# A change to a kernel

A Trainium2 kernel in Tile for eight cores. Each change is traced through the code before it is run; then its result is given, and at the end why.

## The inputs

From the reference program:

~~~python
D_MODEL = 1024
BATCH = 1
SEQ = 512
DEPTH = 1
HEAD_DIM = 64
MIX_WIDTH = D_MODEL
GROUP_WIDTH = MIX_WIDTH // 4
CONV_WIDTH = 3
POOL_WINDOWS = (2, 4, 8, 16)
POOL_GROUP = GROUP_WIDTH // len(POOL_WINDOWS)
DSA_HEADS = GROUP_WIDTH // HEAD_DIM
IDX_HEADS = 8
IDX_DIM = 64
DSA_TOPK_MAX = 256
MOBA_HEADS = GROUP_WIDTH // HEAD_DIM
MOBA_BLOCK = 256
MOBA_TOPB_MAX = 3
REL_BUCKETS = 32
REL_MAX_DIST = 128
N_ATTN_HEADS = DSA_HEADS + MOBA_HEADS
D_FF = -(-8 * D_MODEL // (3 * 256)) * 256
PLE_DIM = 256
Q_BLOCK = 128
MOBA_Q_BLOCK = 64
RMS_EPS = 1e-6
SPLIT_SIZES = (GROUP_WIDTH, GROUP_WIDTH, GROUP_WIDTH,
               GROUP_WIDTH,
               GROUP_WIDTH, GROUP_WIDTH, GROUP_WIDTH, IDX_HEADS * IDX_DIM, IDX_DIM, IDX_HEADS,
               GROUP_WIDTH, GROUP_WIDTH, GROUP_WIDTH)
IN_COLS = sum(SPLIT_SIZES)
kernel_name = "hybrid_conv_pool_dsa_moba_trunk"
_drawn_inputs = setup_float32
def setup_float32(seed: int = 0) -> dict:
    key = jax.random.key(0)
    ks = jax.random.split(key, 20)
    f32 = jnp.float32
    def nrm(k, shape, scale):
        return jax.random.normal(k, shape, f32) * scale
    def gain(k, shape):
        return 1.0 + 0.05 * jax.random.normal(k, shape, f32)
    return {
        "x": nrm(ks[0], (BATCH, SEQ, D_MODEL), 1.0),
        "p": nrm(ks[1], (DEPTH, BATCH, SEQ, PLE_DIM), 1.0),
        "rel_bias": nrm(ks[2], (N_ATTN_HEADS, REL_BUCKETS), 0.5),
        "g_mix_pre": gain(ks[3], (DEPTH, D_MODEL)),
        "w_in": nrm(ks[4], (DEPTH, D_MODEL, IN_COLS), D_MODEL ** -0.5),
        "conv_w": nrm(ks[5], (DEPTH, CONV_WIDTH, GROUP_WIDTH), CONV_WIDTH ** -0.5),
        "pool_w": nrm(ks[6], (DEPTH, len(POOL_WINDOWS), POOL_GROUP, POOL_GROUP), POOL_GROUP ** -0.5),
        "pool_scale": gain(ks[7], (DEPTH, GROUP_WIDTH)),
        "w_out": nrm(ks[8], (DEPTH, MIX_WIDTH, D_MODEL), MIX_WIDTH ** -0.5),
        "g_mix_post": gain(ks[9], (DEPTH, D_MODEL)),
        "g_ffn_pre": gain(ks[10], (DEPTH, D_MODEL)),
        "w_gate_up": nrm(ks[11], (DEPTH, D_MODEL, 2 * D_FF), D_MODEL ** -0.5),
        "w_down": nrm(ks[12], (DEPTH, D_FF, D_MODEL), D_FF ** -0.5),
        "g_ffn_post": gain(ks[13], (DEPTH, D_MODEL)),
        "g_ple": gain(ks[14], (DEPTH, D_MODEL)),
        "w_ple_gate": nrm(ks[15], (DEPTH, D_MODEL, D_MODEL), D_MODEL ** -0.5),
        "w_ple_proj": nrm(ks[16], (DEPTH, PLE_DIM, D_MODEL), PLE_DIM ** -0.5),
    }
def setup_float32(seed=0):
    import zlib
    import numpy as np
    out = dict(_drawn_inputs(seed))
    spreads = {}
    factors = {'g_ple': 23.858}
    for name, (base, spread) in spreads.items():
        noise = np.random.default_rng([zlib.crc32(name.encode()), seed]).standard_normal(out[name].shape)
        drawn = base * np.exp(spread * noise) if base else spread * noise
        out[name] = __import__('jax').numpy.asarray(drawn.astype(out[name].dtype))
    for name, factor in factors.items():
        out[name] = (out[name] * factor).astype(out[name].dtype)
    return out
def setup_inputs():
    return {k: jnp.asarray(v).astype(jnp.bfloat16) for k, v in setup_float32(0).items()}
~~~

## The kernel

This version passes the check below. Lines that stand in the diff are not repeated here, as marked.

~~~python
import math
import ml_dtypes
import numpy as np
import concourse.bass as bass
from concourse import mybir
F32 = mybir.dt.float32
BF = mybir.dt.bfloat16
I32 = mybir.dt.int32
ALU = mybir.AluOpType
AF = mybir.ActivationFunctionType
AX = mybir.AxisListType.X
GRP = [list(range(8))]
NEG = -1.0e30
EPS = 1e-6
def input_shard_spec():
    return {}
def _bucket(n):
    n = np.maximum(n, 0)
    nf = np.maximum(n, 1).astype(np.float32)
    large = 16 + (np.log(nf / np.float32(16)) / np.float32(math.log(8.0)) * np.float32(16)).astype(np.int32)
    return np.where(n < 16, n, np.minimum(large, 31))
def _consts():
    bf = ml_dtypes.bfloat16
    c = {}
    i = np.arange(1024)
    d = 511 - i
    oh = np.zeros((33, 1024), np.float32)
    oh[_bucket(d), i] = 1.0
# ... lines 29 to 43 stand in the diff
        for k in range(8):
            t = 64 * k + np.arange(64)
            cm[k, 64 * h:64 * h + 64] = np.where(s[None] <= t[:, None], 1e-30, NEG)
    c["cm"] = cm.reshape(1024, 256).astype(bf)
    ic = np.zeros((8, 128, 2, 64), np.float32)
    for k in range(8):
        t = 64 * k + np.arange(64)
        for g, w in enumerate((2, 4, 8, 16)):
            ic[k, (g % 2) * 64:(g % 2) * 64 + 64, g // 2] = 1.0 / np.minimum(t + 1, w)
    c["ic"] = ic.reshape(1024, 128)
    return c
def kernel(tc, ins, outs):
    nc = tc.nc
    with (
        tc.sbuf_pool(name="sb", bufs=1) as P,
        tc.sbuf_pool(name="wk", bufs=2) as W,
        tc.psum_pool(name="ps", bufs=1) as PS,
        tc.tile_pool(name="dr", bufs=1, space=bass.MemoryType.DRAM) as DR,
        tc.manual_schedule(),
    ):
        _body(tc, nc, ins, outs[0], P, W, PS, DR)
def _body(tc, nc, ins, out, P, W, PS, DR):
    consts = {k: nc.inline_tensor(v, name="k_" + k) for k, v in _consts().items()}
    V, S, G, T = nc.vector, nc.scalar, nc.gpsimd, nc.tensor
# ... lines 68 to 242 stand in the diff
        rl = sb(f"rl{m}", [128, 512])
        if m % 2:
            V.tensor_scalar(out=rl[:], in0=pl[:], scalar1=0.0, scalar2=None, op0=ALU.max)
        else:
            S.activation(out=rl[:], in_=pl[:], func=AF.Relu)
        rls.append(rl)
    for m in range(4):
        for h in range(2):
            T.matmul(psc[64 * h:64 * h + 64, 0:256], lhsT=D[:, m, :], rhs=rls[m][:, 256 * h:256 * h + 256],
                     start=False, stop=m == 3, skip_group_check=True)
# ... lines 253 to 265 stand in the diff
    pown = sb("pown", [64, 256])
    nc.sync.dma_start(out=pown[:], in_=ins["p"][0, 0, bass.ds(pid * 64, 64), :])
    hb = sb("hb", [128, 4, 512])
    bap = bvd[:]
    for h in range(2):
        nc.sync.dma_start(out=hb[64 * h:64 * h + 64],
                          in_=bass.AP(bap.tensor, bap.offset + h * 1024 + 448 - pid * 64,
                                      [[1, 64], [2048, 4], [1, 512]]))
    wo = sb("wo", [128, 8, 1024])
    wod = ins["w_out"][0].rearrange("(k p) f -> p k f", p=128)
    pw = sb("pw", [128, 2, 64])
    for h in range(2):
        G.dma_start(out=pw[64 * h:64 * h + 64], in_=ins["pool_w"][0].rearrange("(j g) c d -> g c j d", g=2)[h])
    wrk = sb("wrk", [128, 256], F32)
    def topk(rounds):
        for r in rounds:
            cur = sc if r == 0 else wrk
            V.max(out=ext[:, 1 + 8 * r:9 + 8 * r], in_=cur[:])
            if r < 15:
                V.match_replace(out=wrk[:], in_to_replace=ext[:, 1 + 8 * r:9 + 8 * r], in_values=cur[:],
                                imm_value=-3.0e38)
    kall = sb("kall", [64, 8, 512])
    qall = sb("qall", [64, 8, 64])
# ... lines 289 to 316 stand in the diff
        cc.wait_inc(cc.sems[3], 16, acquire=[zr[:]])
    for q in range(4):
        d = nc.sync.dma_start(out=wo[:, 2 * q:2 * q + 2], in_=wod[:, 2 * q:2 * q + 2])
        if q == 0:
            after(d, zev)
    wgu = sb("wgu", [128, 2, 8, 352])
    gud = ins["w_gate_up"][0].rearrange("(k p) f -> p k f", p=128)
    for q in range(2):
        for h in range(2):
            nc.sync.dma_start(out=wgu[:, h, 4 * q:4 * q + 4],
                              in_=gud[:, 4 * q:4 * q + 4, bass.ds(pid * 352 + 2816 * h, 352)])
    wdn = sb("wdn", [128, 3, 1024])
# ... lines 329 to 335 stand in the diff
    S.copy(out=gv[:], in_=pvc[:, 0:40])
    def gB(n, a=0, b=8):
        return gv[:, 8 * n + a:8 * n + b].unsqueeze(2).to_broadcast([128, b - a, 64])
    yT = sb("yT", [128, 8, 64])
    def logits(i, p, last):
        a = bank(i, "att")
        T.matmul(a[:], lhsT=J2, rhs=hb[:, p, :], start=True, stop=False, skip_group_check=True)
        for h in range(2):
            T.matmul(a[64 * h:64 * h + 64, :], lhsT=qall[:, 2 * p + h, :], rhs=kall[:, 2 * p + h, :],
                     start=False, stop=last, skip_group_check=True)
        return a
    st = {}
    def soft1(p, a):
        mx = W.tile([128, 1], F32, name="mx")
        V.tensor_reduce(out=mx[:], in_=a[:], axis=AX, op=ALU.max, negate=True)
        pr = W.tile([128, 512], BF, name="pr")
        sm = W.tile([128, 1], F32, name="sm")
        S.activation(out=pr[:], in_=a[:], func=AF.Exp, bias=mx[:], accum_out=sm[:])
        st[p] = pr, sm
    def soft2(p):
        rc = W.tile([128, 1], F32, name="rc")
        V.reciprocal(out=rc[:], in_=st[p][1][:])
# ... lines 358 to 392 stand in the diff
    G.tensor_tensor(out=s4[:, :, 3:80], in0=s2[:, :, 3:80], in1=s2[:, :, 1:78], op=ALU.add)
    s8 = sb("s8", [128, 80], F32)
# ... lines 395 to 407 stand in the diff
        G.tensor_tensor(out=pd[sl, g // 2, :], in0=s[sl, 16:80], in1=ic[sl, g // 2, :], op=ALU.mult)
    pdb = sb("pdb", [128, 2, 64])
    G.tensor_tensor(out=pdb[:], in0=pd[:], in1=zr[:, 6:8, 16:80], op=ALU.subtract)
# ... lines 411 to 417 stand in the diff
            T.matmul(pp[sl, 64 * j:64 * j + 64], lhsT=pw[sl, j, :], rhs=pdb[sl, j, :], start=True, stop=True)
# ... lines 419 to 429 stand in the diff
            T.matmul(pmx[:, 64 * m:64 * m + 64], lhsT=wo[:, kt, 128 * m:128 * m + 128], rhs=yT[:, kt, :],
                     start=start and m == 0, stop=stop, skip_group_check=True)
    for n, kt in enumerate((6, 7, 2, 3, 0, 1)):
        wout(kt, n == 0, False)
    V.tensor_copy(out=bext[0:64, 1:129], in_=ext[64:128, 1:129])
    V.tensor_copy(out=bext[64:128, 1:129], in_=ext[0:64, 1:129])
    mn = sb("mn", [128, 129], F32)
    bx = bext[:]
    V.tensor_tensor(out=mn[:], in0=ext[:], in1=bass.AP(bx.tensor, bx.offset + 128, [list(bx.ap[0]), [-1, 129]]),
                    op=ALU.min)
    thr = sb("thr", [128, 1], F32)
# ... lines 441 to 456 stand in the diff
        S.activation(out=sq[:], in_=src, func=AF.Square)
        pn = bank(i, "pn")
        for m in range(8):
            T.matmul(pn[:, 0:64], lhsT=ones[:], rhs=sq[:, m, :], start=m == 0, stop=m == 7)
        ln = W.tile([128, 64], F32, name="ln")
        S.activation(out=ln[:], in_=pn[:, 0:64], func=AF.Ln, scale=1.0 / 1024, bias=eps[:])
# ... lines 463 to 490 stand in the diff
    for i, (a, b) in enumerate(CH):
        for m in range(3):
            for h in range(2):
                for k in range(a, b):
# ... lines 495 to 516 stand in the diff
    fr = [sb(f"fr{c}", [128, 8, b - a, 64]) for c, (a, b) in enumerate(MC)]
    pfs = bank(6, "pfs")
    with tc.collective(replica_groups=GRP, shared_outs=[f[:] for f in fr], sems=3) as cc:
        pf = {}
        def down(m, kts):
            if m not in pf:
                pf[m] = bank((7, 0, 1, 2, 3, 7, 0, 1)[m], "pf")
            for kt in kts:
                n = NM[kt]
                T.matmul(pf[m][:], lhsT=wdn[0:n, kt, 128 * m:128 * m + 128], rhs=hid[0:n, kt, :], start=kt == 0,
                         stop=kt == 2)
        def fev(m):
            c = [i for i, (a, b) in enumerate(MC) if a <= m < b][0]
            o = fp[c][:, :, m - MC[c][0], :]
            src = pf[m][:].rearrange("p (s f) -> p s f", s=8)
            if m % 2:
                V.tensor_copy(out=o, in_=src)
            else:
                S.copy(out=o, in_=src)
            if m + 1 == MC[c][1]:
                cc.remote_dma_broadcast_einops(fr[c][:], fp[c][:], remote_sem=cc.sems[c],
                                               rearrange="R p S m f -> S p R m f")
        for m in range(5):
            down(m, (0, 1))
        for m in range(5):
            down(m, (2,))
            fev(m)
        for m in range(5, 8):
            down(m, (0, 1, 2))
            fev(m)
        ppo = bank(4, "ppo", BF)
        for k in range(2):
            T.transpose(ppo[:, 64 * k:64 * k + 64], pown[:, 128 * k:128 * k + 128], ident[0:64, 0:64])
        poT = sb("poT", [128, 2, 64])
        S.copy(out=poT[:].rearrange("p k f -> p (k f)"), in_=ppo[:, 0:128])
        ppw = bank(5, "ppw")
        for k in range(2):
            for h in range(2):
                T.matmul(ppw[64 * h:64 * h + 64, :], lhsT=poT[:, k, :], rhs=wpp[:, k, 512 * h:512 * h + 512],
                         start=k == 0, stop=k == 1, skip_group_check=True)
        pwh = sb("pwh", [128, 512])
        S.mul(out=pwh[:], in_=ppw[:], mul=0.5)
        for c, (a, b) in enumerate(MC):
            cc.wait_inc(cc.sems[c], 16, acquire=[fr[c][:]])
# ... lines 561 to 578 stand in the diff
        for c in range(2):
            sl = slice(256 * c, 256 * c + 256)
            pgl = bank(c, "pgl")
# ... lines 582 to 591 stand in the diff
            cc.remote_dma_broadcast_einops(fall[c][:], fin[c][:], remote_sem=cc.sems[c], repeat="R p f -> S p R f")
        for c in range(2):
            cc.wait_inc(cc.sems[c], 16, acquire=[fall[c][:]])
    od = out[0].rearrange("(r p) (h c f) -> c h p r f", p=64, h=2, c=2)
    for c in range(2):
        nc.sync.dma_start(out=od[c, 0], in_=fall[c][0:64])
        nc.scalar.dma_start(out=od[c, 1], in_=fall[c][64:128])
~~~

## The check

Each version is built for the chip and then run in the instruction-level simulator with its race detector on. The run must end, and the outputs must be finite and agree with the reference within bounds. A version can fail by a data race, a semaphore race, a deadlock, NaN or inf, wrong values, a read of memory that it has not written, or a refusal by the build. The simulator fills memory that was never written with NaN and refuses most reads of bytes that still belong to an earlier tile. Tile gives a tile its slot at its first write; tiles of one tag take their slots in the order in which the code first writes them, while other ready work may be reordered; a deadlock over slots is found when the kernel is built.

## Change 1, to the kernel above

~~~diff
--- before.py
+++ after.py
@@ -29,15 +29,12 @@
     oh[:, d < 0] = 0.0
     oh[32, d < 0] = NEG
     c["oh"] = oh.astype(bf)
-    eye = np.eye(128, dtype=np.float32)
     e64 = np.eye(64, dtype=np.float32)
     z = np.zeros((64, 64), np.float32)
     j64 = e64[::-1]
     j2 = np.block([[j64, z], [z, j64]])
-    e0 = np.block([[e64, e64], [z, z]])
-    e1 = np.block([[z, z], [e64, e64]])
-    st = np.concatenate([e64, e64], 0)
-    c["mats"] = np.concatenate([eye, j2, e0, e1, st], 1).astype(bf)
+    ee = np.block([[e64, e64], [e64, e64]])
+    c["mats"] = np.concatenate([j2, ee], 1).astype(bf)
     cm = np.zeros((8, 128, 256), np.float32)
     for h in range(2):
         s = 256 * h + np.arange(256)
@@ -68,175 +65,145 @@
     x, w_in = ins["x"][0], ins["w_in"][0]
     def bank(i, name, dt=F32):
         return PS.tile([128, 512 if dt == F32 else 1024], dt, name=name, tag=f"b{i}")
-    def sb(name, shape, dt=BF):
-        return P.tile(shape, dt, name=name)
+    def sb(name, shape, dt=BF, tag=None):
+        return P.tile(shape, dt, name=name, tag=tag or name)
     def after(dma, inst):
         tc.add_manual_dep(dma.ins, inst.ins.name,
                           mybir.DependencyInfo(mybir.DependencyClass.Sync, mybir.DependencyReason.DATA),
                           reason="hold the load back")
-    mats = sb("mats", [128, 576])
-    S.dma_start(out=mats[:], in_=consts["mats"][:, :])
-    ident, J2, E0, E1, st2 = (mats[:, 0:128], mats[:, 128:256], mats[:, 256:384], mats[:, 384:512], mats[:, 512:576])
     gpr = sb("gpr", [8, 128])
     S.dma_start(out=gpr[:], in_=ins["g_mix_pre"][0].rearrange("(k p) -> k p", p=128))
+    S.preload_act_table_set("natural_log_exp_and_others")
     wkd = w_in.rearrange("(k p) f -> p k f", p=128)
-    wik = sb("wik", [128, 8, 72])
-    S.dma_start(out=wik[:], in_=wkd[:, :, 2304:2376])
-    S.preload_act_table_set("natural_log_exp_and_others")
-    xa = sb("xa", [128, 4, 1024])
+    xa = sb("xa", [128, 4, 1024], tag="big0")
     for j in range(4):
         nc.sync.dma_start(out=xa[:, j, :], in_=x[128 * j:128 * j + 128, :])
+    wik = sb("wik", [128, 8, 72])
+    nc.sync.dma_start(out=wik[:], in_=wkd[:, :, 2304:2376])
+    wiq = sb("wiq", [128, 8, 512], tag="big1")
+    for q in range(4):
+        nc.sync.dma_start(out=wiq[:, 2 * q:2 * q + 2], in_=wkd[:, 2 * q:2 * q + 2, 1792:2304])
     pid = nc.sync.partition_id()
-    xo = sb("xo", [64, 1024])
-    nc.sync.dma_start(out=xo[:], in_=x[bass.ds(pid * 64, 64), :])
-    wiq = sb("wiq", [128, 8, 512])
+    tpid = T.partition_id()
+    own = bass.ds(tpid * 64, 64)
     cm = sb("cm", [128, 256])
     nc.sync.dma_start(out=cm[:], in_=consts["cm"][bass.ds(pid * 128, 128), :])
-    for q in range(2):
-        nc.sync.dma_start(out=wiq[:, 4 * q:4 * q + 4], in_=wkd[:, 4 * q:4 * q + 4, 1792:2304])
     ones = sb("ones", [128, 128])
     G.memset(ones[:], 1.0)
-    zwin = sb("zwin", [128, 8, 80])
-    G.memset(zwin[:, 0, 0:16], 0.0)
-    eps = sb("eps", [128, 1], F32)
-    G.memset(eps[:], EPS)
+    idt = sb("idt", [128, 128])
+    G.affine_select(out=idt[:], in_=ones[:], pattern=[[-1, 128]], compare_op=ALU.is_equal, fill=0.0, base=0,
+                    channel_multiplier=1)
+    ident = idt[:]
+    onesf = sb("onesf", [128, 128], F32)
+    G.memset(onesf[:], 32.0)
     nhalf = sb("nhalf", [128, 1], F32)
     G.memset(nhalf[:], -0.5)
     qs = sb("qs", [128, 1], F32)
     G.memset(qs[:], 1.0)
     G.memset(qs[0:64], 0.125)
+    zwin = sb("zwin", [128, 8, 80])
+    G.memset(zwin[:, 0, 0:16], 0.0)
+    eps = sb("eps", [128, 1], F32)
+    G.memset(eps[:], EPS)
     ext = sb("ext", [128, 129], F32)
     G.memset(ext[:, 0:1], 3.0e38)
     bext = sb("bext", [128, 129], F32)
     G.memset(bext[:, 0:1], 3.0e38)
     relT = sb("relT", [33, 8])
     G.memset(relT[32:33, :], 1.0)
-    relb = sb("relb", [8, 32])
-    G.dma_start(out=relb[:], in_=ins["rel_bias"][:, :])
-    oh = sb("oh", [33, 1024])
-    G.dma_start(out=oh[:], in_=consts["oh"][:, :])
     code = sb("code", [128, 256], I32)
     for h in range(2):
         G.iota(code[64 * h:64 * h + 64, :], pattern=[[-1, 256]], base=511 - 256 * h, channel_multiplier=0)
-    vecs = sb("vecs", [40, 128])
-    for n, g in enumerate(("g_mix_post", "g_ffn_pre", "g_ffn_post", "g_ple")):
-        G.dma_start(out=vecs[8 * n:8 * n + 8], in_=ins[g][0].rearrange("(k p) -> k p", p=128))
-    G.dma_start(out=vecs[32:34], in_=ins["pool_scale"][0].rearrange("(k p) -> k p", p=128))
-    G.dma_start(out=vecs[34:40], in_=ins["conv_w"][0].rearrange("w (k p) -> (w k) p", p=128))
-    warm = bank(7, "warm")
-    for i in range(20):
-        T.matmul(warm[:, 0:128], lhsT=ones[:], rhs=ones[:], start=True, stop=True)
+    def warm(i, n):
+        w = bank(i, "warm")
+        for _ in range(n):
+            T.matmul(w[:, 0:128], lhsT=ones[:], rhs=ones[:], start=True, stop=True)
+    warm(7, 16)
     pg = bank(4, "pg", BF)
     T.transpose(pg[:, 0:8], gpr[:], ident[0:8, 0:8])
     gp = sb("gp", [128, 8], F32)
     V.tensor_copy(out=gp[:], in_=pg[:, 0:8])
-    gp32 = sb("gp32", [128, 8], F32)
-    V.tensor_scalar(out=gp32[:], in0=gp[:], scalar1=32.0, scalar2=None, op0=ALU.mult)
     ss = sb("ss", [128, 4], F32)
     rs = sb("rs", [128, 4], F32)
+    rsx = sb("rsx", [128, 4], F32)
     junk = sb("junk", [128, 1024])
-    junk2 = sb("junk2", [128, 1024])
     xg = sb("xg", [128, 8, 512])
     pik = bank(5, "pik")
-    ik = sb("ik", [128, 512])
-    def sumsq(j):
-        if j % 2:
-            V.scalar_tensor_tensor(out=junk2[:], in0=xa[:, j, :], scalar=1.0, in1=xa[:, j, :], op0=ALU.mult,
-                                   op1=ALU.mult, accum_out=ss[:, j:j + 1])
-        else:
-            S.activation(out=junk[:], in_=xa[:, j, :], func=AF.Square, accum_out=ss[:, j:j + 1])
+    prs = bank(6, "prs")
+    px = []
+    for j in range(4):
+        b = bank(j, f"px{j}", BF)
+        for k in range(8):
+            T.transpose(b[:, 128 * k:128 * k + 128], xa[:, j, 128 * k:128 * k + 128], ident)
+        px.append(b[:].rearrange("p (k f) -> p k f", k=8))
+        S.activation(out=junk[:], in_=xa[:, j, :], func=AF.Square, accum_out=ss[:, j:j + 1])
         G.tensor_scalar(out=ss[:, j:j + 1], in0=ss[:, j:j + 1], scalar1=1024 * EPS, scalar2=None, op0=ALU.add)
         G.tensor_tensor(out=rs[:, j:j + 1], in0=ss[:, j:j + 1], in1=nhalf[:], op=ALU.pow)
-    dgs = {}
-    def diag(j):
-        hi, lo = W.tile([128, 128], BF, name="dgh"), W.tile([128, 128], BF, name="dgl")
-        V.tensor_scalar(out=hi[:], in0=ident, scalar1=rs[:, j:j + 1], scalar2=None, op0=ALU.mult)
-        V.scalar_tensor_tensor(out=lo[:], in0=ident, scalar=rs[:, j:j + 1], in1=hi[:], op0=ALU.mult, op1=ALU.subtract)
-        dgs[j] = hi, lo
-    pxs = {}
-    def turn(j):
-        for h in range(2):
-            pxs[j, h] = b = bank(2 * (j % 2) + h, f"px{j}{h}")
-            for k in range(4):
-                for n, d in enumerate(dgs[j]):
-                    T.matmul(b[:, 128 * k:128 * k + 128], lhsT=xa[:, j, 512 * h + 128 * k:512 * h + 128 * k + 128],
-                             rhs=d[:], start=n == 0, stop=n == 1)
-    def evac(j):
+        G.tensor_scalar(out=rsx[:, j:j + 1], in0=rs[:, j:j + 1], scalar1=32.0, scalar2=None, op0=ALU.mult)
+    def evac(j, n):
         sl = slice(128 * j, 128 * j + 128)
-        V.tensor_tensor(out=xg[:, 0:4, sl], in0=pxs[j, 0][:].rearrange("p (k f) -> p k f", k=4),
-                        in1=gp32[:, 0:4].unsqueeze(2).to_broadcast([128, 4, 128]), op=ALU.mult)
-        for k in range(4):
-            S.activation(out=xg[:, 4 + k, sl], in_=pxs[j, 1][:, 128 * k:128 * k + 128], func=AF.Identity,
-                         scale=gp32[:, 4 + k:5 + k])
+        V.tensor_tensor(out=xg[:, 0:n, sl], in0=px[j][:, 0:n], in1=gp[:, 0:n].unsqueeze(2).to_broadcast([128, n, 128]),
+                        op=ALU.mult)
+        for k in range(n, 8):
+            S.activation(out=xg[:, k, sl], in_=px[j][:, k], func=AF.Identity, scale=gp[:, k:k + 1])
     def ikmm(j):
         sl = slice(128 * j, 128 * j + 128)
         for k in range(8):
             for h in range(2):
                 T.matmul(pik[64 * h:64 * h + 64, sl], lhsT=wik[:, k, 0:64], rhs=xg[:, k, sl], start=k == 0,
                          stop=k == 7, skip_group_check=True)
-    sumsq(0)
-    sumsq(1)
-    sumsq(2)
-    diag(0)
-    turn(0)
-    diag(1)
-    turn(1)
-    sumsq(3)
-    evac(0)
-    diag(2)
-    evac(1)
-    diag(3)
-    turn(2)
-    turn(3)
+    def rbc(j):
+        dg = W.tile([128, 128], F32, name="dg")
+        V.tensor_scalar(out=dg[:], in0=ident, scalar1=rs[:, j:j + 1], scalar2=None, op0=ALU.mult)
+        T.matmul(prs[:, 128 * j:128 * j + 128], lhsT=onesf[:], rhs=dg[:], start=True, stop=True)
+    evac(0, 8)
+    evac(1, 8)
+    evac(2, 8)
     ikmm(0)
-    pxo = bank(4, "pxo", BF)
+    ikmm(1)
+    evac(3, 4)
+    rbc(0)
+    rbc(1)
+    rbc(2)
+    rbc(3)
+    ikmm(2)
+    ikmm(3)
+    rB = sb("rB", [128, 512], F32)
+    S.copy(out=rB[:], in_=prs[:])
+    ik = sb("ik", [128, 512])
+    V.tensor_tensor(out=ik[:], in0=pik[:], in1=rB[:], op=ALU.mult)
+    relb = sb("relb", [8, 32])
+    S.dma_start(out=relb[:], in_=ins["rel_bias"][:, :])
+    oh = sb("oh", [33, 1024])
+    S.dma_start(out=oh[:], in_=consts["oh"][:, :])
+    piw = bank(4, "piw")
     for k in range(8):
-        T.transpose(pxo[:, 64 * k:64 * k + 64], xo[:, 128 * k:128 * k + 128], ident[0:64, 0:64])
-    pxo3 = pxo[:, 0:512].rearrange("p (k f) -> p k f", k=8)
-    xog = sb("xog", [128, 8, 64])
-    V.tensor_tensor(out=xog[:], in0=pxo3, in1=gp[:].unsqueeze(2).to_broadcast([128, 8, 64]), op=ALU.mult)
-    evac(2)
-    evac(3)
-    ikmm(1)
-    piq = bank(6, "piq")
-    for k in range(8):
-        for h in range(2):
-            T.matmul(piq[64 * h:64 * h + 64, 256:264], lhsT=xog[:, k, :], rhs=wik[:, k, 64:72], start=k == 0,
-                     stop=k == 7, skip_group_check=True)
+        T.matmul(piw[0:64, 0:8], lhsT=xg[:, k, own], rhs=wik[:, k, 64:72], start=k == 0, stop=k == 7)
     iw = sb("iw", [128, 8], F32)
-    S.copy(out=iw[:], in_=piq[:, 256:264])
+    S.copy(out=iw[0:64], in_=piw[0:64, 0:8])
+    S.copy(out=iw[64:128], in_=piw[0:64, 0:8])
     D = sb("D", [128, 4, 64])
     for h in range(2):
         sl = slice(64 * h, 64 * h + 64)
-        G.tensor_tensor(out=D[sl], in0=st2[sl].unsqueeze(1).to_broadcast([64, 4, 64]),
+        G.tensor_tensor(out=D[sl], in0=idt[sl, sl].unsqueeze(1).to_broadcast([64, 4, 64]),
                         in1=iw[sl, h::2].unsqueeze(2).to_broadcast([64, 4, 64]), op=ALU.mult)
-    ikmm(2)
-    ikmm(3)
-    S.copy(out=ik[:, 0:256], in_=pik[:, 0:256])
-    V.tensor_copy(out=ik[:, 256:512], in_=pik[:, 256:512])
-    piq2 = bank(1, "piq2")
+    piq = bank(1, "piq")
     for k in range(8):
         for m in range(4):
-            T.matmul(piq2[:, 64 * m:64 * m + 64], lhsT=wiq[:, k, 128 * m:128 * m + 128], rhs=xog[:, k, :],
+            T.matmul(piq[:, 64 * m:64 * m + 64], lhsT=wiq[:, k, 128 * m:128 * m + 128], rhs=xg[:, k, own],
                      start=k == 0 and m == 0, stop=k == 7, skip_group_check=True)
     iq = sb("iq", [128, 4, 64])
-    S.copy(out=iq[:].rearrange("p m f -> p (m f)"), in_=piq2[:, 0:256])
-    prl = bank(4, "prl", BF)
-    T.transpose(prl[0:32, 0:8], relb[:], ident[0:8, 0:8])
-    S.copy(out=relT[0:32, :], in_=prl[0:32, 0:8])
-    bvs = sb("bvs", [8, 1024])
-    for h in range(2):
-        pb = bank(4 + 2 * h, "pb")
-        T.matmul(pb[0:8, :], lhsT=relT[:], rhs=oh[:, 512 * h:512 * h + 512], start=True, stop=True)
-        if h:
-            V.tensor_copy(out=bvs[:, 512 * h:512 * h + 512], in_=pb[0:8, :])
-        else:
-            S.copy(out=bvs[:, 512 * h:512 * h + 512], in_=pb[0:8, :])
+    S.copy(out=iq[:].rearrange("p m f -> p (m f)"), in_=piq[:, 0:256])
+    vecs = sb("vecs", [40, 128])
+    for n, g in enumerate(("g_mix_post", "g_ffn_pre", "g_ffn_post", "g_ple")):
+        G.dma_start(out=vecs[8 * n:8 * n + 8], in_=ins[g][0].rearrange("(k p) -> k p", p=128))
+    G.dma_start(out=vecs[32:34], in_=ins["pool_scale"][0].rearrange("(k p) -> k p", p=128))
+    G.dma_start(out=vecs[34:40], in_=ins["conv_w"][0].rearrange("w (k p) -> (w k) p", p=128))
     psc = bank(7, "psc")
     T.matmul(psc[:, 0:256], lhsT=ident, rhs=cm[:], start=True, stop=False, skip_group_check=True)
     rls = []
     for m in range(4):
-        pl = bank((0, 2, 3, 1)[m], "pl")
+        pl = bank((0, 2, 3, 5)[m], "pl")
         for h in range(2):
             sl = slice(64 * h, 64 * h + 64)
             T.matmul(pl[sl, :], lhsT=iq[sl, m, :], rhs=ik[sl, :], start=True, stop=True)
@@ -253,13 +220,26 @@
     sc = sb("sc", [128, 256], F32)
     V.scalar_tensor_tensor(out=sc[:].bitcast(I32), in0=psc[:, 0:256].bitcast(I32), scalar=-512, in1=code[:],
                            op0=ALU.bitwise_and, op1=ALU.bitwise_or)
+    prl = bank(4, "prl", BF)
+    T.transpose(prl[0:32, 0:8], relb[:], ident[0:8, 0:8])
+    S.copy(out=relT[0:32, :], in_=prl[0:32, 0:8])
+    bvs = sb("bvs", [8, 1024])
+    for h in range(2):
+        pb = bank(6 if h else 1, "pb")
+        T.matmul(pb[0:8, :], lhsT=relT[:], rhs=oh[:, 512 * h:512 * h + 512], start=True, stop=True)
+        S.copy(out=bvs[:, 512 * h:512 * h + 512], in_=pb[0:8, :])
     bvd = DR.tile([8, 1024], BF, name="bvd")
+    wz = sb("wz", [128, 8, 128])
+    nc.sync.dma_start(out=wz[:], in_=wkd[:, :, bass.ds(pid * 128, 128)])
     hoff = pid * 64 + (pid >= 4) * 1096
     wqkv = sb("wqkv", [128, 8, 3, 64])
     for j in range(3):
         nc.sync.dma_start(out=wqkv[:, :, j, :], in_=wkd[:, :, bass.ds(hoff + 1024 + 256 * j, 64)])
-    wz = sb("wz", [128, 8, 128])
-    nc.sync.dma_start(out=wz[:], in_=wkd[:, :, bass.ds(pid * 128, 128)])
+    mats = sb("mats", [128, 256])
+    nc.sync.dma_start(out=mats[:], in_=consts["mats"][:, :])
+    J2, E0, E1 = mats[:, 0:128], mats[0:64, 128:256], mats[64:128, 128:256]
+    xo = sb("xo", [64, 1024])
+    nc.sync.dma_start(out=xo[:], in_=x[bass.ds(pid * 64, 64), :])
     nc.sync.dma_start(out=bvd[:], in_=bvs[:])
     ic = sb("ic", [128, 2, 64], F32)
     nc.sync.dma_start(out=ic[:].rearrange("p a b -> p (a b)"), in_=consts["ic"][bass.ds(pid * 128, 128), :])
@@ -289,28 +269,33 @@
     vall = sb("vall", [128, 8, 4, 64])
     zr = sb("zr", [128, 8, 80])
     with tc.collective(replica_groups=GRP, shared_outs=[qall[:], kall[:], vall[:], zr[:]], sems=4) as cc:
-        pqk = bank(0, "pqk")
+        pz = bank(0, "pz")
+        for k in range(8):
+            T.matmul(pz[:], lhsT=wz[:, k, :], rhs=xg[:, k, :], start=k == 0, stop=k == 7)
+        zf = sb("zf", [128, 512], F32)
+        S.copy(out=zf[:], in_=pz[:])
+        G.tensor_tensor(out=zwin[:, :, 16:80], in0=zf[:].rearrange("p (s f) -> p s f", s=8),
+                        in1=rB[:].rearrange("p (s f) -> p s f", s=8), op=ALU.mult)
+        G.tensor_copy(out=zwin[:, 1:8, 0:16], in_=zwin[:, 0:7, 64:80])
+        cc.remote_dma_broadcast_einops(zr[:], zwin[:], remote_sem=cc.sems[3], rearrange="R p S f -> S p R f")
+        pqk = bank(2, "pqk")
         for k in range(8):
             T.matmul(pqk[:], lhsT=wqkv[:, k, 0:2, :], rhs=xg[:, k, :], start=k == 0, stop=k == 7)
+        topk(range(0, 4))
         qk = sb("qk", [128, 512])
-        S.activation(out=qk[:], in_=pqk[:], func=AF.Identity, scale=qs[:])
+        V.scalar_tensor_tensor(out=qk[:], in0=pqk[:], scalar=qs[:], in1=rB[:], op0=ALU.mult, op1=ALU.mult)
         cc.remote_dma_broadcast_einops(kall[:], qk[64:128, :], remote_sem=cc.sems[0], repeat="R p f -> S p R f")
         cc.remote_dma_broadcast_einops(qall[:], qk[0:64, :].rearrange("p (s f) -> p s f", s=8),
                                        remote_sem=cc.sems[1], rearrange="R p S f -> S p R f")
-        pv = bank(2, "pv")
+        pv = bank(3, "pv")
         for j in range(4):
             for k in range(8):
                 T.matmul(pv[:, 64 * j:64 * j + 64], lhsT=xg[:, k, 128 * j:128 * j + 128], rhs=wqkv[:, k, 2, :],
                          start=k == 0, stop=k == 7)
         vv = sb("vv", [128, 4, 64])
-        S.copy(out=vv[:].rearrange("p a b -> p (a b)"), in_=pv[:, 0:256])
+        for j in range(4):
+            zev = S.activation(out=vv[:, j], in_=pv[:, 64 * j:64 * j + 64], func=AF.Identity, scale=rsx[:, j:j + 1])
         cc.remote_dma_broadcast_einops(vall[:], vv[:], remote_sem=cc.sems[2], repeat="R p j f -> S p R j f")
-        pz = bank(3, "pz")
-        for k in range(8):
-            T.matmul(pz[:], lhsT=wz[:, k, :], rhs=xg[:, k, :], start=k == 0, stop=k == 7)
-        zev = S.copy(out=zwin[:, :, 16:80], in_=pz[:].rearrange("p (s f) -> p s f", s=8))
-        G.tensor_copy(out=zwin[:, 1:8, 0:16], in_=zwin[:, 0:7, 64:80])
-        cc.remote_dma_broadcast_einops(zr[:], zwin[:], remote_sem=cc.sems[3], rearrange="R p S f -> S p R f")
         cc.wait_inc(cc.sems[0], 16, acquire=[kall[:]])
         cc.wait_inc(cc.sems[1], 16, acquire=[qall[:]])
         cc.wait_inc(cc.sems[2], 16, acquire=[vall[:]])
@@ -329,7 +314,6 @@
     wdd = ins["w_down"][0]
     nc.sync.dma_start(out=wdn[:, 0:2], in_=wdd[bass.ds(pid * 352, 256), :].rearrange("(k p) f -> p k f", p=128))
     nc.sync.dma_start(out=wdn[0:96, 2], in_=wdd[bass.ds(pid * 352 + 256, 96), :])
-    topk(range(0, 7))
     pvc = bank(1, "pvc", BF)
     T.transpose(pvc[:, 0:40], vecs[:], ident[0:40, 0:40])
     gv = sb("gv", [128, 40], F32)
@@ -358,35 +342,35 @@
         dgb = W.tile([128, 128], BF, name="dgb")
         V.tensor_scalar(out=dgb[:], in0=ident, scalar1=rc[:], scalar2=None, op0=ALU.mult)
         st[p] += (dgb,)
-    def av(p, i):
+    def av1(p, i, eng=None):
         pr, _, dgb = st[p]
         pt = bank(i, "pt")
         for t in range(4):
             T.matmul(pt[:, 128 * t:128 * t + 128], lhsT=pr[:, 128 * t:128 * t + 128], rhs=dgb[:], start=True,
                      stop=True)
         ptb = W.tile([128, 4, 2, 64], BF, name="ptb")
-        S.copy(out=ptb[:].rearrange("p a b c -> p (a b c)"), in_=pt[:])
+        if eng is V:
+            V.tensor_copy(out=ptb[:].rearrange("p a b c -> p (a b c)"), in_=pt[:])
+        else:
+            S.copy(out=ptb[:].rearrange("p a b c -> p (a b c)"), in_=pt[:])
+        st[p] += (ptb,)
+    def av2(p, i):
+        ptb = st[p][3]
         po = bank(i, "po")
         for t in range(4):
             for h in range(2):
                 T.matmul(po[64 * h:64 * h + 64, 0:64], lhsT=vall[:, 2 * p + h, t, :], rhs=ptb[:, t, h, :],
                          start=t == 0, stop=t == 3, skip_group_check=True)
         S.copy(out=yT[:, 4 + p, :], in_=po[:, 0:64])
-    a2 = logits(3, 2, True)
-    a3 = logits(4, 3, True)
-    att = [logits(5, 0, False), logits(6, 1, False)]
-    soft1(2, a2)
-    topk([7])
-    soft1(3, a3)
-    topk([8])
-    soft2(2)
-    topk([9])
-    soft2(3)
-    topk(range(10, 16))
-    av(2, 0)
-    av(3, 1)
     zh = sb("zh", [128, 2, 80], F32)
     G.tensor_tensor(out=zh[:], in0=zr[:, 2:4, :], in1=zr[:, 0:2, :], op=ALU.mult)
+    ct = []
+    for w in range(3):
+        t = sb(f"ct{w}", [128, 2, 64], F32)
+        for k in range(2):
+            S.activation(out=t[:, k], in_=zh[:, k, 14 + w:78 + w], func=AF.Identity,
+                         scale=gv[:, 34 + 2 * w + k:35 + 2 * w + k])
+        ct.append(t)
     s2 = sb("s2", [128, 2, 80], F32)
     G.tensor_tensor(out=s2[:, :, 1:80], in0=zr[:, 6:8, 1:80], in1=zr[:, 6:8, 0:79], op=ALU.add)
     s4 = sb("s4", [128, 2, 80], F32)
@@ -395,13 +379,6 @@
     G.tensor_tensor(out=s8[:, 7:80], in0=s4[:, 1, 7:80], in1=s4[:, 1, 3:76], op=ALU.add)
     s16 = sb("s16", [128, 80], F32)
     G.tensor_tensor(out=s16[:, 15:80], in0=s8[:, 15:80], in1=s8[:, 7:72], op=ALU.add)
-    ct = []
-    for w in range(3):
-        t = sb(f"ct{w}", [128, 2, 64], F32)
-        for k in range(2):
-            S.activation(out=t[:, k], in_=zh[:, k, 14 + w:78 + w], func=AF.Identity,
-                         scale=gv[:, 34 + 2 * w + k:35 + 2 * w + k])
-        ct.append(t)
     pd = sb("pd", [128, 2, 64], F32)
     for g, s in enumerate((s2[:, 0, :], s4[:, 0, :], s8[:], s16[:])):
         sl = slice(64 * (g % 2), 64 * (g % 2) + 64)
@@ -411,7 +388,23 @@
     G.tensor_tensor(out=ct[0][:], in0=ct[0][:], in1=ct[1][:], op=ALU.add)
     G.tensor_tensor(out=ct[0][:], in0=ct[0][:], in1=ct[2][:], op=ALU.add)
     G.tensor_tensor(out=yT[:, 0:2, :], in0=ct[0][:], in1=zr[:, 4:6, 16:80], op=ALU.mult)
-    pp = bank(2, "pp")
+    a2 = logits(4, 2, True)
+    a3 = logits(1, 3, True)
+    att = [logits(5, 0, False), logits(6, 1, False)]
+    topk(range(4, 8))
+    soft1(2, a2)
+    topk([8])
+    soft1(3, a3)
+    topk([9])
+    soft2(2)
+    topk([10])
+    soft2(3)
+    topk(range(11, 16))
+    av1(2, 0)
+    av1(3, 2)
+    av2(2, 0)
+    av2(3, 2)
+    pp = bank(3, "pp")
     for j in range(2):
         for h in range(2):
             sl = slice(64 * h, 64 * h + 64)
@@ -419,11 +412,18 @@
     for j in range(2):
         S.activation(out=yT[:, 2 + j, :], in_=pp[:, 64 * j:64 * j + 64], func=AF.Identity,
                      scale=gv[:, 32 + j:33 + j])
-    pxo2 = bank(3, "pxo2", BF)
+    pxo2 = bank(1, "pxo2", BF)
     for k in range(8):
         T.transpose(pxo2[:, 64 * k:64 * k + 64], xo[:, 128 * k:128 * k + 128], ident[0:64, 0:64])
     xoT = sb("xoT", [128, 8, 64])
     S.copy(out=xoT[:], in_=pxo2[:, 0:512].rearrange("p (k f) -> p k f", k=8))
+    xog = sb("xog", [128, 8, 64])
+    G.tensor_tensor(out=xog[:], in0=xoT[:], in1=gB(1), op=ALU.mult)
+    gg = sb("gg", [128, 16], F32)
+    G.tensor_tensor(out=gg[:, 0:8], in0=gv[:, 0:8], in1=gv[:, 8:16], op=ALU.mult)
+    G.tensor_tensor(out=gg[:, 8:16], in0=gv[:, 16:24], in1=gv[:, 24:32], op=ALU.mult)
+    def ggB(n):
+        return gg[:, 8 * n:8 * n + 8].unsqueeze(2).to_broadcast([128, 8, 64])
     pmx = bank(7, "pmx")
     def wout(kt, start, stop):
         for m in range(8):
@@ -441,16 +441,20 @@
     V.tensor_reduce(out=thr[:], in_=mn[:], axis=AX, op=ALU.max)
     mneg = sb("mneg", [128, 256])
     V.tensor_scalar(out=mneg[:], in0=sc[:], scalar1=thr[:], scalar2=NEG, op0=ALU.is_lt, op1=ALU.mult)
+    warm(3, 40)
     for p in (0, 1):
-        T.matmul(att[p][:, 0:256], lhsT=E0, rhs=mneg[:], start=False, stop=True, skip_group_check=True)
-        T.matmul(att[p][:, 256:512], lhsT=E1, rhs=mneg[:], start=False, stop=True, skip_group_check=True)
+        T.matmul(att[p][:, 0:256], lhsT=E0, rhs=mneg[0:64], start=False, stop=True, skip_group_check=True)
+        T.matmul(att[p][:, 256:512], lhsT=E1, rhs=mneg[64:128], start=False, stop=True, skip_group_check=True)
+    warm(3, 24)
     soft1(0, att[0])
     soft1(1, att[1])
     soft2(0)
     soft2(1)
-    av(0, 0)
+    av1(0, 0)
+    av1(1, 1, V)
+    av2(0, 0)
+    av2(1, 1)
     wout(4, False, False)
-    av(1, 1)
     wout(5, False, True)
     def rstd(src, name, i):
         sq = W.tile([128, 8, 64], BF, name="sq")
@@ -463,28 +467,31 @@
         rb = sb(name, [128, 64])
         S.activation(out=rb[:], in_=ln[:], func=AF.Exp, scale=-0.5)
         return rb[:].unsqueeze(1).to_broadcast([128, 8, 64])
-    def resid(src, n, base, name, i):
-        t1 = W.tile([128, 8, 64], BF, name="t1")
-        rb = rstd(src, name + "r", i)
-        V.tensor_tensor(out=t1[:], in0=src, in1=gB(n), op=ALU.mult)
+    CH = ((0, 2), (2, 8))
+    x1g = [sb(f"x1g{i}", [128, b - a, 64]) for i, (a, b) in enumerate(CH)]
+    hall = [sb(f"hall{i}", [128, 8, b - a, 64]) for i, (a, b) in enumerate(CH)]
+    hr = sb("hr", [128, 8, 64])
+    with tc.collective(replica_groups=GRP, shared_outs=[h[:] for h in hall] + [hr[:]], sems=3) as cc:
+        mix = pmx[:].rearrange("p (m f) -> p m f", m=8)
+        rb = rstd(mix, "r1", 2)
+        u = sb("u1", [128, 8, 64])
+        V.tensor_tensor(out=u[:], in0=mix, in1=ggB(0), op=ALU.mult)
+        warm(3, 24)
+        for i, (a, b) in enumerate(CH):
+            V.tensor_tensor(out=u[:, a:b], in0=u[:, a:b], in1=rb[:, a:b], op=ALU.mult)
+            V.tensor_tensor(out=x1g[i][:], in0=u[:, a:b], in1=xog[:, a:b], op=ALU.add)
+            cc.remote_dma_broadcast_einops(hall[i][:], x1g[i][:], remote_sem=cc.sems[i], repeat="R p k f -> S p R k f")
+        t1 = sb("t1a", [128, 8, 64])
+        V.tensor_tensor(out=t1[:], in0=mix, in1=gB(0), op=ALU.mult)
         V.tensor_tensor(out=t1[:], in0=t1[:], in1=rb, op=ALU.mult)
-        o = sb(name, [128, 8, 64])
-        V.tensor_tensor(out=o[:], in0=t1[:], in1=base[:], op=ALU.add)
-        return o
-    x1 = resid(pmx[:].rearrange("p (m f) -> p m f", m=8), 0, xoT, "x1", 2)
-    t1 = W.tile([128, 8, 64], BF, name="t1")
-    rb = rstd(x1[:], "h2r", 3)
-    V.tensor_tensor(out=t1[:], in0=x1[:], in1=gB(1), op=ALU.mult)
-    S.preload_act_table(AF.Tanh)
-    CH = ((0, 2), (2, 8))
-    h2 = [sb(f"h2_{i}", [128, b - a, 64]) for i, (a, b) in enumerate(CH)]
-    hall = [sb(f"hall{i}", [128, 8, b - a, 64]) for i, (a, b) in enumerate(CH)]
-    with tc.collective(replica_groups=GRP, shared_outs=[h[:] for h in hall], sems=2) as cc:
-        for i, (a, b) in enumerate(CH):
-            V.tensor_tensor(out=h2[i][:], in0=t1[:, a:b], in1=rb[:, a:b], op=ALU.mult)
-            cc.remote_dma_broadcast_einops(hall[i][:], h2[i][:], remote_sem=cc.sems[i], repeat="R p k f -> S p R k f")
+        x1 = sb("x1", [128, 8, 64])
+        V.tensor_tensor(out=x1[:], in0=t1[:], in1=xoT[:], op=ALU.add)
+        rb2 = rstd(x1[:], "r2", 3)
+        S.preload_act_table(AF.Tanh)
+        cc.remote_dma_broadcast_einops(hr[:], rb2[:, 0], remote_sem=cc.sems[2], repeat="R p f -> S p R f")
         for i in range(2):
             cc.wait_inc(cc.sems[i], 16, acquire=[hall[i][:]])
+        cc.wait_inc(cc.sems[2], 16, acquire=[hr[:]])
     hid = sb("hid", [128, 3, 512])
     NM = (128, 128, 96)
     pgu = [(bank(2 * m, f"pgt{m}"), bank(2 * m + 1, f"put{m}")) for m in range(3)]
@@ -495,22 +502,29 @@
                     T.matmul(pgu[m][h][0:NM[m], :], lhsT=wgu[:, h, k, 128 * m:128 * m + NM[m]], rhs=hall[i][:, :, k - a, :],
                              start=k == 0, stop=k == 7, skip_group_check=True)
     hold = None
+    hrf = hr[:].rearrange("p r f -> p (r f)")
     for m in range(3):
         n = NM[m]
+        ga = W.tile([128, 512], F32, name="ga")
+        V.tensor_tensor(out=ga[0:n], in0=pgu[m][0][0:n, :], in1=hrf[0:n], op=ALU.mult)
         th = W.tile([128, 512], BF, name="th")
-        t = S.activation(out=th[0:n], in_=pgu[m][0][0:n, :], func=AF.Tanh, scale=0.5)
+        t = S.activation(out=th[0:n], in_=ga[0:n], func=AF.Tanh, scale=0.5)
         hold = hold or t
+        gr = W.tile([128, 512], BF, name="gr")
+        V.tensor_tensor(out=gr[0:n], in0=ga[0:n], in1=hrf[0:n], op=ALU.mult)
         ta = W.tile([128, 512], BF, name="ta")
-        V.scalar_tensor_tensor(out=ta[0:n], in0=th[0:n], scalar=1.0, in1=pgu[m][0][0:n, :], op0=ALU.add, op1=ALU.mult)
+        V.scalar_tensor_tensor(out=ta[0:n], in0=th[0:n], scalar=1.0, in1=gr[0:n], op0=ALU.add, op1=ALU.mult)
         V.scalar_tensor_tensor(out=hid[0:n, m, :], in0=ta[0:n], scalar=0.5, in1=pgu[m][1][0:n, :], op0=ALU.mult,
                                op1=ALU.mult)
+    x1c = sb("x1c", [128, 8, 64])
+    G.tensor_tensor(out=x1c[:], in0=x1[:], in1=gB(3), op=ALU.mult)
     wpp = sb("wpp", [128, 2, 1024])
     d = nc.sync.dma_start(out=wpp[:], in_=ins["w_ple_proj"][0].rearrange("(k p) f -> p k f", p=128))
     after(d, hold)
-    wpg = sb("wpg", [128, 8, 1024])
     pgd = ins["w_ple_gate"][0].rearrange("(k p) f -> p k f", p=128)
+    wpg = [sb(f"wpg{q}", [128, 4, 1024], tag=f"big{q}") for q in range(2)]
     for q in range(4):
-        nc.sync.dma_start(out=wpg[:, 2 * q:2 * q + 2], in_=pgd[:, 2 * q:2 * q + 2])
+        nc.sync.dma_start(out=wpg[q // 2][:, 2 * (q % 2):2 * (q % 2) + 2], in_=pgd[:, 2 * q:2 * q + 2])
     S.preload_act_table_set("natural_log_exp_and_others")
     MC = ((0, 3), (3, 6), (6, 8))
     fp = [sb(f"fp{c}", [128, 8, b - a, 64]) for c, (a, b) in enumerate(MC)]
@@ -561,18 +575,37 @@
     for c, (a, b) in enumerate(MC):
         for r in range(8):
             T.matmul(pfs[:, 64 * a:64 * b], lhsT=ident, rhs=fr[c][:, r], start=r == 0, stop=r == 7)
-    x2 = resid(pfs[:].rearrange("p (m f) -> p m f", m=8), 2, x1, "x2", 2)
-    t1 = W.tile([128, 8, 64], BF, name="t1")
-    rb = rstd(x2[:], "h3r", 3)
-    V.tensor_tensor(out=t1[:], in0=x2[:], in1=gB(3), op=ALU.mult)
+    f = pfs[:].rearrange("p (m f) -> p m f", m=8)
+    rb = rstd(f, "r3", 2)
+    S.preload_act_table(AF.Tanh)
+    u = sb("u2", [128, 8, 64])
+    V.tensor_tensor(out=u[:], in0=f, in1=ggB(1), op=ALU.mult)
+    t1 = sb("t1b", [128, 8, 64])
+    warm(3, 24)
+    V.tensor_tensor(out=u[:], in0=u[:], in1=rb, op=ALU.mult)
     h3 = sb("h3", [128, 8, 64])
-    V.tensor_tensor(out=h3[:], in0=t1[:], in1=rb, op=ALU.mult)
-    S.preload_act_table(AF.Tanh)
+    V.tensor_tensor(out=h3[:], in0=u[:], in1=x1c[:], op=ALU.add)
+    V.tensor_tensor(out=t1[:], in0=f, in1=gB(2), op=ALU.mult)
+    V.tensor_tensor(out=t1[:], in0=t1[:], in1=rb, op=ALU.mult)
+    x2 = sb("x2", [128, 8, 64])
+    V.tensor_tensor(out=x2[:], in0=t1[:], in1=x1[:], op=ALU.add)
+    sq3 = sb("sq3", [128, 8, 64])
+    V.tensor_tensor(out=sq3[:], in0=x2[:], in1=x2[:], op=ALU.mult)
+    pn3 = bank(2, "pn3")
     px2 = bank(4, "px2")
-    for m in range(8):
-        h = m // 4
-        T.matmul(px2[64 * h:64 * h + 64, 128 * (m % 4):128 * (m % 4) + 128], lhsT=x2[:, m, :], rhs=ident,
-                 start=True, stop=True)
+    ms3 = sb("ms3", [128, 1], F32)
+    r3 = sb("r3", [128, 1], F32)
+    def rows():
+        for k in range(8):
+            for h in range(2):
+                T.matmul(pn3[64 * h:64 * h + 64, 0:1], lhsT=sq3[:, k, :], rhs=ones[:, 0:1], start=k == 0, stop=k == 7,
+                         skip_group_check=True)
+        V.tensor_scalar(out=ms3[:], in0=pn3[:, 0:1], scalar1=4.0 / 1024, scalar2=4 * EPS, op0=ALU.mult, op1=ALU.add)
+        G.tensor_tensor(out=r3[:], in0=ms3[:], in1=nhalf[:], op=ALU.pow)
+        for m in range(8):
+            h = m // 4
+            T.matmul(px2[64 * h:64 * h + 64, 128 * (m % 4):128 * (m % 4) + 128], lhsT=x2[:, m, :], rhs=ident,
+                     start=True, stop=True)
     fin = [sb(f"fin{c}", [128, 256]) for c in range(2)]
     fall = [sb(f"fall{c}", [128, 8, 256]) for c in range(2)]
     with tc.collective(replica_groups=GRP, shared_outs=[f[:] for f in fall], sems=2) as cc:
@@ -582,10 +615,12 @@
             for k in range(8):
                 for h in range(2):
                     T.matmul(pgl[64 * h:64 * h + 64, 0:256], lhsT=h3[:, k, :],
-                             rhs=wpg[:, k, 512 * h + 256 * c:512 * h + 256 * c + 256],
+                             rhs=wpg[k // 4][:, k % 4, 512 * h + 256 * c:512 * h + 256 * c + 256],
                              start=k == 0, stop=k == 7, skip_group_check=True)
+            if c == 0:
+                rows()
             tg = W.tile([128, 256], BF, name="tg")
-            S.activation(out=tg[:], in_=pgl[:, 0:256], func=AF.Tanh, scale=0.5)
+            S.activation(out=tg[:], in_=pgl[:, 0:256], func=AF.Tanh, scale=r3[:])
             gpw = W.tile([128, 256], F32, name="gpw")
             V.scalar_tensor_tensor(out=gpw[:], in0=tg[:], scalar=1.0, in1=pwh[:, sl], op0=ALU.add, op1=ALU.mult)
             V.tensor_tensor(out=fin[c][:], in0=gpw[:], in1=px2[:, sl], op=ALU.add)
~~~

### Trace

1. The diff, in order.
- Constants: `mats` shrinks to j2 plus `ee` (256 columns).
- Prologue: `sb` gains a tag. `xa`/`wiq` go to `big0`/`big1`. `idt` comes from `affine_select`, and `onesf` holds 32.0. `tpid` slices `xg`.
- Norm: plain transposes into banks 0-3, `xg` without rstd, and `rB` through bank 6.
- Index: `piw` (bank 4), `piq` (bank 1), `D` from `idt`, `pl` in banks 0, 2, 3, 5.
- Bias: `prl` bank 4, `pb` banks 1 and 6. `mats` and `xo` load later.
- First collective: z first, `topk(range(0, 4))`, `rB` and `rsx` scaling.
- Attention: `av` splits into `av1`/`av2`, banks move, `E0`/`E1` contract over 64 rows, `warm` is added.
- FFN collective: `x1g` and `hr`, three semaphores. `ga`/`gr` are added, and `wpg` takes the `big` tags.
- Tail: `x1c`, `u2`, `rows()`, and a tanh scale of `r3`.

2. Constants and new names. `mats` columns 0:128 are J2 and 128:256 are `ee`. The DMA into `mats` precedes `logits` and the mask matmuls. `idt` keeps `ones` where p - i == 0, and `ones` is memset before it on the same engine. `D` reads `idt[sl, sl]`, which is a 64x64 identity for h=0 and for h=1. `iw` gets both halves from `piw[0:64]`. All bytes are written before they are read.

3. Tag `big0`: `xa` is 4*1024*2 = 8192 bytes and `wpg0` is 4*1024*2 = 8192. `big1`: `wiq` is 8*512*2 = 8192, as is `wpg1`. The last readers of `xa` are the transposes and Squares; those of `wiq` are the `piq` matmuls. None depends on `wpg`, so each slot frees. SBUF drops by about 16 KiB here, against a few KiB each for `rB`, `zf`, `ga`, `gr` and `hr`.

4. Is the name `r3` used twice? `rstd(f, "r3", 2)` makes `[128, 64]` BF, and `sb("r3", [128, 1], F32)` follows with the same tag and one slot. The slot is the maximum, 128 bytes. The second tile is first written in `rows()` by `G.tensor_tensor(out=r3[:]...)`. The last read of the first is the `t1b` multiply, which feeds `x2`, `sq3`, `pn3` and `ms3`, and so precedes that write. No cycle arises.

5. Scaling. `ss` becomes sum + 1024*EPS, so `rs` is rstd/32. `rsx` multiplies by 32, and `rB` sums 32*diag(rs) down the partitions, giving rstd on every row. For j=0, columns 0:128 of `prs` hold tokens 0..127; for j=3, columns 384:512. `ik`, `zwin` and `qk` multiply by `rB`, and `vv[:, j]` by `rsx[:, j]` with tokens on partitions. Query scale in `iq` and `iw` was already missing before (`xog` came from raw `xo`), and a positive row scale leaves the top-k alone. The values agree.

6. FFN algebra. `x1g` is x1*g_ffn_pre without rstd. `ga` = gate*r and `gr` = ga*r, so `hid` = 0.5*(1+tanh(ga/2))*gate*r*up*r. `hr` order (r f) matches `hall[i][:, :, k - a, :]`. In the tail, `ms3` is 4*mean + 4*EPS, and its -0.5 power is rstd/2, which is the tanh scale. `h3` = f*rb*g2*g3 + x1*g3. This closes.

7. Semaphores. The FFN collective asks for `sems=3`. `hall0`, `hall1` and `hr` use 0, 1 and 2, each waited at 16 with its own acquire. The first collective keeps four. No semaphore is shared by two broadcasts of one collective.

8. Bank turnover. Bank 1: px1, piq, pb, pvc, a3, pxo2, pt. Bank 3: px3, pl, pv, pp, warm, warm, warm, pn. Bank 4: pg, piw, prl, a2. Each earlier tile's readers come before the next first write and depend on nothing later. `warm` has no reader, and it ends with its own matmuls.

9. Engine legality. GpSimd reads only SBUF: `zf` was copied out of `pz` first, and `ms3` comes through VectorE. `ga` takes one PSUM and one SBUF input. `qk` takes PSUM `pqk`, pointer `qs` and SBUF `rB`. All are legal.

10. Mask matmuls: do two row tiles write one bank? Lines: `T.matmul(att[p][:, 0:256], lhsT=E0, rhs=mneg[0:64], ...)` then `T.matmul(att[p][:, 256:512], lhsT=E1, rhs=mneg[64:128], ...)`. `E0` is `mats[0:64, 128:256]`: 64 contraction rows at partition 0. `E1` is `mats[64:128, 128:256]`: 64 rows at partition 64. Values are right, since output row i gets mneg[i % 64] from each half.
For p=0 both write `att[0]`, bank 5, all 128 partitions, columns 0:256 and 256:512: one 2 KiB bank, four shared quadrants. For p=1 the same happens in bank 6.
The Trainium skill's TensorE page says small-K matmuls on different row groups run concurrently, starting about 4 ns apart; 256 columns take over 100 ns, so they overlap. The PSUM page says two TensorE writes from different row tiles of one tiling mode into one bank × quadrant raise a collision, at four or more fp32 columns, and that software must order them. Disjoint columns do not help, being the same bank.

11. What orders the pair? Both are on TensorE in one queue, and no instruction of another engine stands between them. Tile gives same-bank TensorE pairs queue order only, which does not cover row tiles. The old code used 128-row `E0` and `E1`, zero-padded, so both occupied all rows.

12. Does another pair do this? `pl` uses rows 0:64 and 64:128, but writes `pl[sl]`: partitions 0-63 and 64-127, different quadrants. `pp` does likewise. `av2` and `logits` contract from row 0 or over 128 rows. Only the mask pair shares quadrants.

13. Weighing. Reuse of `r3`, the `big` tags, scaling and semaphores closed on printed lines. The one place left open is the back-to-back `E0`/`E1` pair in banks 5 and 6, met on every schedule because the two are adjacent on TensorE. The forecast is a PSUM bank conflict between row tiles, reported as a race, with some doubt whether the detector models it.

Verdict before the run: it fails with a data race (chance of passing: 35 in 100).

### Result

The version failed with a data race.

~~~text
concourse.bass_interp.WorkerRaceCondition: Worker process crashed during simulation: 1 (exit code 1), 2 (exit code 1), 3 (exit code 1), 4 (exit code 1), 5 (exit code 1), 6 (exit code 1), 7 (exit code 1), 8 (exit code 1)
Worker 1 raised bass_rust.PsumBankConflict: PSUM bank conflict (core 0): PE WRITE(att_586) and the earlier PE WRITE(att_586) both use PSUM bank 2, partitions 0-31, and nothing orders them: the earlier instruction is PE instruction #722 and engine PE is only synchronized with PE instructions through #528. PSUM collision: two Tensor Engine matmuls from different row tiles (stationary operands at SBUF partitions 0 and 64, tiling mode 64x128) write the same PSUM bank quadrant (partitions 0-127 and 0-127) without ordering. The PE array runs different row tiles of one tiling mode concurrently; on tr [cut]
Prior Instruction I-790 :  PE Matmult wait:S[DVE_88]>=56 out=[dt.float32@att_586_set:[[512, 128], [1, 256]]] in=[dt.bfloat16@mneg_747_set:[[256, 64], [1, 256]], dt.bfloat16@mats_430_set+128:[[256, 64], [1, 128]]] start_tensor_calc=False stop_tensor_calc=True tile_size=(64, 128) tile_position=(0, 0) ldweights=False  layer=timed_kernel
Current Instruction I-791 :  PE Matmult out=[dt.float32@att_586_set+256:[[512, 128], [1, 256]]] in=[dt.bfloat16@mneg_747_set+16384:[[256, 64], [1, 256]], dt.bfloat16@mats_430_set+16512:[[256, 64], [1, 128]]] start_tensor_calc=False stop_tensor_calc=True tile_size=(64, 128) tile_position=(64, 0) ldweights=False  update:S[PE_88]+=2 layer=timed_kernel
Prior Instruction Traceback:
File "kernel.py", line 61, in kernel
_body(tc, nc, ins, outs[0], P, W, PS, DR)
File "kernel.py", line 446, in _body
T.matmul(att[p][:, 0:256], lhsT=E0, rhs=mneg[0:64], start=False, stop=True, skip_group_check=True)
~~~

## Trying a fix

Step 10 found it: #722 (I-790) contracts at tile_position (0, 0) and I-791 at (64, 0), both into att_586, one bank. The repair must supply one shared row tile: zero-padded 128-row `E0` and `E1` against all of `mneg`; elsewhere the printed half-row pairs write different quadrants.

~~~diff
--- before.py
+++ after.py
@@ -34,6 +34,7 @@
     j64 = e64[::-1]
     j2 = np.block([[j64, z], [z, j64]])
-    ee = np.block([[e64, e64], [e64, e64]])
-    c["mats"] = np.concatenate([j2, ee], 1).astype(bf)
+    e0 = np.block([[e64, e64], [z, z]])
+    e1 = np.block([[z, z], [e64, e64]])
+    c["mats"] = np.concatenate([j2, e0, e1], 1).astype(bf)
     cm = np.zeros((8, 128, 256), np.float32)
     for h in range(2):
@@ -236,7 +237,7 @@
     for j in range(3):
         nc.sync.dma_start(out=wqkv[:, :, j, :], in_=wkd[:, :, bass.ds(hoff + 1024 + 256 * j, 64)])
-    mats = sb("mats", [128, 256])
+    mats = sb("mats", [128, 384])
     nc.sync.dma_start(out=mats[:], in_=consts["mats"][:, :])
-    J2, E0, E1 = mats[:, 0:128], mats[0:64, 128:256], mats[64:128, 128:256]
+    J2, E0, E1 = mats[:, 0:128], mats[:, 128:256], mats[:, 256:384]
     xo = sb("xo", [64, 1024])
     nc.sync.dma_start(out=xo[:], in_=x[bass.ds(pid * 64, 64), :])
@@ -444,6 +445,6 @@
     warm(3, 40)
     for p in (0, 1):
-        T.matmul(att[p][:, 0:256], lhsT=E0, rhs=mneg[0:64], start=False, stop=True, skip_group_check=True)
-        T.matmul(att[p][:, 256:512], lhsT=E1, rhs=mneg[64:128], start=False, stop=True, skip_group_check=True)
+        T.matmul(att[p][:, 0:256], lhsT=E0, rhs=mneg[:], start=False, stop=True, skip_group_check=True)
+        T.matmul(att[p][:, 256:512], lhsT=E1, rhs=mneg[:], start=False, stop=True, skip_group_check=True)
     warm(3, 24)
     soft1(0, att[0])
~~~

All four mask matmuls now use the full array rows, so each bank's pair has one row tile and queue order is enough. The zero blocks meet only 0 or -1e30, both finite, so the sums stay the same. `mats` grows by 256 bytes per partition, small beside the room freed by the `big` tags. The FFN collective and the tail come after the stop and may hide a second fault, though the trace's reading of them closes. Chance of passing: 87 in 100.

The patched version passed the check.

The run confirms that the padded operands end the `att` bank conflict and that nothing later, the FFN collective and the tail included, fails the check; the patched version was not run on a chip. The patch cures the fault. It gives up the 64-row operands and takes 256 more bytes per partition for `mats`; the rest of the change stays. The try's "must supply one shared row tile" is too strict: the page also allows the two writes when software orders them. The printed lines show no other place to mend.

## Why change 1 failed

The rule that decides is the PSUM page's: TensorE writes from different row tiles of one tiling mode must not meet in one bank quadrant at the same time, and software must order them. Before change 1 the zero rows of `e0` and `e1` protected these lines, since both matmuls filled all the array rows. A chip can meet this fault: that page measured error 1004 at four or more fp32 columns, and each mask matmul writes 256. This kernel on a chip: not run.

The trace in hindsight. The forecast was right, and steps 10 and 11 decided it. The trace's bank numbers are those of the tags `b0` to `b7`: what step 10 calls "bank 5" is the tag `b5`, and the message places `att_586` in PSUM bank 2. Step 8's three lists stop short, so its "Each earlier tile's readers come before the next first write" was checked only in part: bank 1 goes on with `po`, `put0`, `pf` twice and `pgl`, bank 3 with `put1`, `pf` and the last `warm`, and bank 4 with `pgt2`, `ppo` and `px2`; banks 0, 2, 5, 6 and 7 are not listed at all. The patched version keeps all of these and passed. Step 12's "Only the mask pair shares quadrants" holds of pairs on two different 64-row tiles of one tiling mode within one PSUM tile: `pl` and `pp` write `sl`, and the 64-row `logits` matmuls both start at partition 0 and write `64 * h:64 * h + 64`. Its "`logits` contract from row 0 or over 128 rows" is true as well: J2 uses 128 rows, then `qall` 64 rows from partition 0, into the same bank; the patched version keeps this. Step 13's doubt whether the detector models row tiles is settled: it does.

To carry over. When a change trims zero-padded matmul operands to fewer contraction rows, check whether neighbouring matmuls of one tiling mode now start at different SBUF partitions, hence different row tiles, while writing the same PSUM bank and quadrants; queue order on TensorE does not separate them.
